# A change to a kernel

A Trainium2 kernel in raw Bass for eight cores. Each change is traced through the code before it is run; then its result is given, and at the end why.

## The inputs

From the reference program:

~~~python
D_MODEL = 1024
BATCH = 8
SEQ = 4096
DEPTH = 1
CHUNK = 64
Q_BLOCK = 128
N_MEM = 256
HEAD_DIM = 64
A_HEADS = 4
A_QK_DIM = HEAD_DIM
A_V_DIM = 2 * HEAD_DIM
B_HEADS = 8
B_DIM = HEAD_DIM
B_LEFT_CHUNKS = 8
B_BAND = B_LEFT_CHUNKS + 1
REL_CLIP = 128
C_HEADS = 4
C_DIM = 128
D_FF = 2816
ROPE_THETA = 10000.0
EPS = 1e-6
NEG = -1e30
N_BRANCH = 3
A_Q = A_HEADS * 2 * A_QK_DIM
A_V = A_HEADS * A_V_DIM
B_W = B_HEADS * B_DIM
C_W = C_HEADS * C_DIM
BRANCH_W = 512
IN_COLS = 2 * A_Q + A_V + 3 * B_W + C_W
def setup_inputs(seed: int = 0) -> dict:
    key = jax.random.key(seed)
    ks = iter(jax.random.split(key, 40))
    L, D, F = DEPTH, D_MODEL, D_FF
    def w(shape, fan_in):
        return jax.random.normal(next(ks), shape, jnp.float32) * (fan_in ** -0.5)
    def gain(shape):
        return 1.0 + 0.01 * jax.random.normal(next(ks), shape, jnp.float32)
    def small(shape, s):
        return s * jax.random.normal(next(ks), shape, jnp.float32)
    return {
        "x": jax.random.normal(next(ks), (BATCH, SEQ, D), jnp.float32),
        "mem": jax.random.normal(next(ks), (BATCH, N_MEM, D), jnp.float32),
        "ffn1_norm": gain((L, D)),
        "ffn1_wg": w((L, D, F), D),
        "ffn1_wu": w((L, D, F), D),
        "ffn1_wd": w((L, F, D), F),
        "mix_norm": gain((L, D)),
        "w_in": w((L, D, IN_COLS), D),
        "a_q_norm": gain((L, A_QK_DIM)),
        "a_k_norm": gain((L, A_QK_DIM)),
        "a_lambda": small((L, 4, A_QK_DIM), 0.1),
        "a_sub_norm": gain((L, A_V_DIM)),
        "b_q_norm": gain((L, B_DIM)),
        "b_k_norm": gain((L, B_DIM)),
        "b_rel_bias": small((L, B_HEADS, 2 * REL_CLIP + 1), 0.1),
        "mem_norm": gain((L, D)),
        "w_mem_kv": w((L, D, 2 * C_W), D),
        "c_q_norm": gain((L, C_DIM)),
        "c_k_norm": gain((L, C_DIM)),
        "w_gate": w((L, D, N_BRANCH * D), D),
        "b_gate": small((L, N_BRANCH * D), 0.01),
        "w_branch": w((L, N_BRANCH, BRANCH_W, D), BRANCH_W),
        "w_out": w((L, D, D), D),
        "ffn2_norm": gain((L, D)),
        "ffn2_wg": w((L, D, F), D),
        "ffn2_wu": w((L, D, F), D),
        "ffn2_wd": w((L, F, D), F),
        "final_norm": gain((L, D)),
    }
~~~

## The kernel

This version passes the check below. Parts that the changes do not touch are left out, as marked.

~~~python
import math
from contextlib import ExitStack
import numpy as np
import concourse.bass as bass
import concourse.mybir as mybir
from concourse.bass_utils import run_bass_kernel_spmd
F32 = mybir.dt.float32
BF16 = mybir.dt.bfloat16
AF = mybir.ActivationFunctionType
ALU = mybir.AluOpType
AX = mybir.AxisListType.X
D = 1024
SEQ = 4096
NMEM = 256
DFF = 2816
NFC = DFF // 128
T = 512
EPS = 1e-6
NSLOT = 4
SLOTW = 4096
LA = 6
LAMBDA_INIT = 0.8 - 0.6 * math.exp(-0.3 * 0)
PV_FFN1, PV_MIX, PV_FFN2, PV_FIN, PV_MEMN = 0, 8, 16, 24, 32
PV_BG = 40
PV_AQ, PV_AK, PV_ASUB, PV_BQ, PV_BK, PV_CQ, PV_CK = 64, 65, 66, 67, 68, 69, 70
PV_SUBROW = 72
PV_LAM = 200
AVW = 130
NPV = PV_LAM + 256
CM_INV1024, CM_BD64, CM_C128, CM_ONES, CM_IDENT, CM_ROT, CM_MASKA, CM_ONESL, CM_ONESR, CM_SEL0, CM_SEL1 = range(11)
NCM = 11
NEG = -30000.0
SM_NEGLAM, SM_GSUB, SM_EPS, SM_ONE = 0, 1, 2, 8
CSCALE = 128.0 ** -0.5
def _fm(w, c0, cw=128):
    k = w.shape[0]
    nk = k // 128
    return np.ascontiguousarray(
        w[:, c0:c0 + cw].reshape(nk, 128, cw).transpose(1, 0, 2).reshape(128, nk * cw))
def build_units():
    units = []
    units.append(("mk", 4096))
    units.append(("mv", 4096))
    for f in (1, 2):
        for i in range(11):
            units.append((f"ffn{f}_up{i}", 4096))
        for dc in range(8):
            units.append((f"ffn{f}_dn{dc}", NFC * 128))
        if f == 1:
            for nm in ("ak", "av", "aq", "bk", "bv", "bq", "cq"):
# ... lines 51 to 63 left out
UNITS, UOFF, WALLW = build_units()
# ... lines 65 to 104 left out
    def colmajor(v):
        return v.reshape(8, 128).T
# ... lines 107 to 161 left out
    def then_inc(self, sem, value=1):
        return self
    def wait_ge(self, sem, value):
        return self
    def matmul(self, *a, **k):
        return self
    def activation(self, *a, **k):
        return self
    def copy(self, *a, **k):
        return self
    def mul(self, *a, **k):
        return self
    def tensor_tensor(self, *a, **k):
        return self
    def scalar_tensor_tensor(self, *a, **k):
        return self
    def tensor_scalar(self, *a, **k):
        return self
    def tensor_copy(self, *a, **k):
        return self
    def reciprocal(self, *a, **k):
        return self
    def reduce_sum(self, *a, **k):
        return self
    def memset(self, *a, **k):
        return self
    def dma_start(self, *a, **k):
        return self
class Waits:
    def __init__(self, e):
        self.e = e
        self.seen = {}
    def wait_ge(self, name, sem, value):
        if value > self.seen.get(name, 0):
            self.seen[name] = value
            self.e.wait_ge(sem, value)
class Values:
    def __init__(self):
        self.sem = {}
        self.names = []
        self.value = {}
        self.bank = {}
        self.dry = True
        self.restart()
    def restart(self):
        self.count = {}
        self.tenants = [0] * 8
    def _sem(self, name):
        if self.dry and name not in self.names:
            self.names.append(name)
        return self.sem.get(name)
    def sig(self, name, *key):
        n = self.count[name] = self.count.get(name, 0) + 1
        assert self.dry or self.value[(name, *key)] == n
        self.value[(name, *key)] = n
        return self._sem(name), 1
    def dsig(self, name, *key):
        n = self.count[name] = self.count.get(name, 0) + 16
        assert self.dry or self.value[(name, *key)] == n
        self.value[(name, *key)] = n
        return self._sem(name), 16
    def at(self, name, *key):
        return name, self._sem(name), (self.value.get((name, *key), 1) if self.dry else self.value[(name, *key)])
    def vacant(self, key, bank):
        n = self.tenants[bank]
        assert self.dry or self.bank[key] == (bank, n)
        self.bank[key] = (bank, n)
        self.tenants[bank] += 1
        return f"free{bank}", self._sem(f"free{bank}"), n
    def filled(self, key):
        return self.sig(f"full{self.bank[key][0]}", key)
    def full(self, key):
        return self.at(f"full{self.bank[key][0]}", key)
    def release(self, key):
        return self._sem(f"free{self.bank[key][0]}"), 1
    def released(self, key):
        b, n = self.bank.get(key, (0, 0))
        return f"free{b}", self._sem(f"free{b}"), n + 1
class Rotation:
    def __init__(self, banks):
        self.n = 0
        self.over(banks)
    def over(self, banks):
        self.banks = list(banks)
        return self
    def take(self):
        b = self.banks[self.n % len(self.banks)]
        self.n += 1
        return b
JOBS = [(nm, i) for nm in ("ak", "av", "aq", "bk", "bv", "bq", "cq") for i in range(4)]
ROPED = ("ak", "aq")
TOKEN_MAJOR = ("av", "bv")
FM = [i for i, (nm, _) in enumerate(JOBS) if nm not in TOKEN_MAJOR]
RP = [i for i, (nm, _) in enumerate(JOBS) if nm in ROPED]
JOB = {j: i for i, j in enumerate(JOBS)}
JOB_CM = {"ak": CM_BD64, "aq": CM_BD64, "bk": CM_BD64, "bq": CM_BD64, "cq": CM_C128}
JOB_PV = {"ak": PV_AK, "aq": PV_AQ, "bk": PV_BK, "bq": PV_BQ, "cq": PV_CQ}
def build_program(S=SEQ, debug=False):
    NT = S // T
    NKB = S // 128
    nc = bass.Bass("TRN2", target_bir_lowering=False)
    xT = nc.dram_tensor("xT", [D, S], F32, kind="ExternalInput").ap()
    memT = nc.dram_tensor("memT", [D, NMEM], F32, kind="ExternalInput").ap()
    wall = nc.dram_tensor("wall", [128, WALLW], F32, kind="ExternalInput").ap()
    pvec_d = nc.dram_tensor("pvec", [128, NPV], F32, kind="ExternalInput").ap()
    cmat_d = nc.dram_tensor("cmat", [128, NCM * 128], F32, kind="ExternalInput").ap()
    cos_d = nc.dram_tensor("cosT", [128, S], F32, kind="ExternalInput").ap()
    sin_d = nc.dram_tensor("sinT", [128, S], F32, kind="ExternalInput").ap()
    btab_d = nc.dram_tensor("btab", [128, 8, 640], F32, kind="ExternalInput").ap()
    outT = nc.dram_tensor("outT", [D, S], F32, kind="ExternalOutput").ap()
    scr = nc.dram_tensor("scr", [128, WALLW], BF16, kind="Internal").ap()
    es = ExitStack()
    def sb(name, shape, dt):
        return es.enter_context(nc.sbuf_tensor(name, shape, dt))
    akT = sb("akT", [128, 4, S], BF16)
    avc = sb("avc", [128, NKB, 4, AVW], BF16)
    bkT = sb("bkT", [128, 4, 1024], BF16)
    bvc = sb("bvc", [128, 8, 512], BF16)
    x_sb = sb("x_sb", [128, 8, T], F32)
    hT = sb("hT", [128, 8, T], BF16)
    U = sb("U", [128, 24, T], BF16)
    wring = sb("wring", [128, NSLOT, SLOTW], BF16)
    cos_sb = sb("cos_sb", [128, T], F32)
    sin_sb = sb("sin_sb", [128, T], F32)
    BT = sb("BT", [128, 8, 640], BF16)
    mkT = sb("mkT", [128, 4, NMEM], BF16)
    mvc = sb("mvc", [128, 2, 512], BF16)
    cm = sb("cm", [128, NCM, 128], BF16)
    pv = sb("pv", [128, NPV], F32)
    sm = sb("sm", [128, 16], F32)
    smb = sb("smb", [128, 24], F32)
    asm = sb("asm", [128, 16], F32)
    sqh = sb("sqh", [128, 2, T], BF16)
    ftmp = sb("ftmp", [128, 6, T], F32)
    etmp = sb("etmp", [128, 6, T], BF16)
    qn = sb("qn", [128, 2, T], BF16)
    ps = [es.enter_context(nc.psum_tensor(f"psb{i}", [128, 512], F32)) for i in range(8)]
    def hid(fc):
        return U[:, fc, :]
    def C(i, m=128):
        return cm[:, i, 0:m]
    def aqT(h):
        return U[:, h, :]
    def bqT(c):
        return U[:, 4 + c, :]
    def cqT(h):
        return U[:, 8 + h, :]
    def oT(n, k):
        return U[:, 12 + 4 * n + k, :]
    def yT(k):
        return U[:, k, :]
    Uf = U[:, 8:24, :].bitcast(F32).rearrange("p (k a) c -> p k (a c)", a=2)
    xflat = x_sb[:, :, :].rearrange("p a b -> p (a b)")
    rn = ftmp[:, 5, :]
    eps_ap = sm[:, SM_EPS:SM_EPS + 1]
    oraw = ftmp[:, 0:3, :].rearrange("p a b -> p (a b)")[:, 0:1032].rearrange("p (a c) -> p a c", c=129)
    odiff = ftmp[:, 5, :].rearrange("p (a c) -> p a c", c=128)
    osqr = oraw[:, 0:4, 0:128]
    onorm = sqh[:, 0, :].rearrange("p (a c) -> p a c", c=128)
    gsub_row = pv[:, PV_SUBROW:PV_SUBROW + 128]
    one_ap = sm[:, SM_ONE:SM_ONE + 1]
    def gain(col):
        return pv[:, col:col + 1]
    def job_dst(t, nm, i):
        if nm == "ak":
            return akT[:, i, t * T:(t + 1) * T]
        if nm == "aq":
            return aqT(i)
        if nm == "bk":
            return bkT[:, i, (t % 2) * T:(t % 2) * T + T]
        if nm == "bq":
            return bqT(i)
        if nm == "cq":
            return cqT(i)
        if nm == "av":
            return avc[:, t * 4 + i, :, 0:128]
        return bvc[:, (t * 4 + i) % 8, :]
    per_tile = [f"ffn1_up{i}" for i in range(11)] + [f"ffn1_dn{dc}" for dc in range(8)]
    per_tile += ["in_ak", "in_av", "in_aq", "in_bk", "in_bv", "in_bq", "in_cq"]
    for dc in range(8):
        per_tile.append(f"gate{dc}")
        if dc % 2 == 0:
            per_tile.append(f"br{dc // 2}")
    per_tile += ["wo0", "wo1"]
    per_tile += [f"ffn2_up{i}" for i in range(11)] + [f"ffn2_dn{dc}" for dc in range(8)]
    stream = ["mk", "mv"] + per_tile * NT
    PT = len(per_tile)
    UIDX = {nm: k for k, (nm, w) in enumerate(UNITS)}
    unit_end = {}
    V = Values()
    sig, dsig, at = V.sig, V.dsig, V.at
    vacant, filled, full, release, released = V.vacant, V.filled, V.full, V.release, V.released
    NORM_GAIN = (PV_FFN1, PV_MIX, PV_FFN2, PV_FIN)
    def b_blocks(t):
        return list(range(max(0, 4 * t - 4), 4 * t + 4))
    def b_cols(t, j):
        qlo, qhi = max(j, 4 * t), min(j + 4, 4 * t + 3)
        return qlo, qhi, (qlo - 4 * t) * 128, (qhi - 4 * t + 1) * 128
    def bank_of(key):
        return ps[V.bank[key][0]]
    def tick(tails):
        for g in list(tails):
            if next(g, "end") == "end":
                tails.remove(g)
    def pe_program(e):
        q = Waits(e)
        pos = [0]
        def unit(name):
            i = pos[0]
            assert stream[i] == name, (stream[i], name)
            pos[0] += 1
            q.wait_ge(*at(f"w{i % NSLOT}", i))
            return i
        def Wv(i, off, n):
            return wring[:, i % NSLOT, off:off + n]
        def stat_mm(t, n, kc, square):
            key = ("st", t, n)
            if kc == 0:
                q.wait_ge(*vacant(key, 7))
            mm = e.matmul(ps[7][:, :], C(CM_INV1024), square, start=(kc == 0), stop=(kc == 7), skip_group_check=True)
            if kc == 7:
                mm.then_inc(*filled(key))
            else:
                mm.then_inc(*sig("statmm", t, n, kc))
        def memory():
            nb = Rotation(range(8))
            q.wait_ge(*at("cm"))
            key = ("ms",)
            q.wait_ge(*vacant(key, b := nb.take()))
            for kc in range(8):
                q.wait_ge(*at("msq", kc // 4))
                mm = e.matmul(ps[b][:, 0:NMEM], C(CM_INV1024), U[:, kc, 0:NMEM], start=(kc == 0), stop=(kc == 7))
            mm.then_inc(*filled(key))
            i = unit("mk")
            for h in range(4):
                key = ("mk", h)
                q.wait_ge(*vacant(key, b := nb.take()))
                for kc in range(8):
                    q.wait_ge(*at("mh", kc))
                    mm = e.matmul(ps[b][:, 0:NMEM], Wv(i, (h * 8 + kc) * 128, 128), hT[:, kc, 0:NMEM],
                                  start=(kc == 0), stop=(kc == 7))
                mm.then_inc(*filled(key))
                key = ("mkst", h)
                q.wait_ge(*vacant(key, b := nb.take()))
                q.wait_ge(*at("mksq", h))
                e.matmul(ps[b][:, 0:NMEM], C(CM_C128), sqh[:, h % 2, 0:NMEM], start=True, stop=True).then_inc(*filled(key))
            unit_end[i] = ("mk", 3)
            i = unit("mv")
            for mb in range(2):
                key = ("mv", mb)
                q.wait_ge(*vacant(key, b := nb.take()))
                for kc in range(8):
                    mm = e.matmul(ps[b][:, :], hT[:, kc, mb * 128:(mb + 1) * 128], Wv(i, kc * 512, 512),
                                  start=(kc == 0), stop=(kc == 7))
                mm.then_inc(*filled(key))
            unit_end[i] = ("mv", 1)
        def ffn(t, f):
            nb = Rotation(range(7))
            n_in, n_out = (0, 1) if f == 1 else (2, 3)
            for fc in range(NFC):
                if fc % 2 == 0:
                    i = unit(f"ffn{f}_up{fc // 2}")
                for part in range(2):
                    key = ("gu"[part], t, f, fc)
                    q.wait_ge(*vacant(key, b := nb.take()))
                    for kc in range(8):
                        q.wait_ge(*at("h", t, n_in, kc))
                        mm = e.matmul(ps[b][:, :], Wv(i, ((2 * (fc % 2) + part) * 8 + kc) * 128, 128), hT[:, kc, :],
                                      start=(kc == 0), stop=(kc == 7))
                    mm.then_inc(*filled(key))
                unit_end[i] = key
            for dc in range(8):
                i = unit(f"ffn{f}_dn{dc}")
                key = ("dn", t, f, dc)
                q.wait_ge(*vacant(key, b := nb.take()))
                for fc in range(NFC):
                    q.wait_ge(*released(("u", t, f, fc)))
                    mm = e.matmul(ps[b][:, :], Wv(i, fc * 128, 128), hid(fc), start=(fc == 0), stop=(fc == NFC - 1))
                mm.then_inc(*filled(key))
                unit_end[i] = key
                if dc >= 1:
                    q.wait_ge(*at("xsq", t, n_out, dc - 1))
                    stat_mm(t, n_out, dc - 1, U[:, 22 + (dc - 1) % 2, :])
            q.wait_ge(*at("xsq", t, n_out, 7))
            stat_mm(t, n_out, 7, U[:, 23, :])
        def projections(t):
            nb = Rotation(range(8))
            slot = {}
            for step in range(len(JOBS) + 2):
                if step < len(JOBS):
                    nm, ci = JOBS[step]
                    if ci == 0:
                        slot[nm] = unit(f"in_{nm}")
                    i = slot[nm]
                    key = ("pj", t, step)
                    q.wait_ge(*vacant(key, b := nb.take()))
                    for kc in range(8):
                        q.wait_ge(*at("h", t, 1, kc))
                        if nm in TOKEN_MAJOR:
                            mm = e.matmul(ps[b][:, :], hT[:, kc, ci * 128:(ci + 1) * 128], Wv(i, kc * 512, 512),
                                          start=(kc == 0), stop=(kc == 7))
                        else:
                            mm = e.matmul(ps[b][:, :], Wv(i, (ci * 8 + kc) * 128, 128), hT[:, kc, :],
                                          start=(kc == 0), stop=(kc == 7))
                    mm.then_inc(*filled(key))
                    unit_end[i] = key
                if step - 1 in FM:
                    key = ("hs", t, step - 1)
                    q.wait_ge(*vacant(key, b := nb.take()))
                    q.wait_ge(*at("hsq", t, step - 1))
                    e.matmul(ps[b][:, :], C(JOB_CM[JOBS[step - 1][0]]), sqh[:, FM.index(step - 1) % 2, :],
                             start=True, stop=True).then_inc(*filled(key))
                if step - 2 in RP:
                    key = ("rt", t, step - 2)
                    q.wait_ge(*vacant(key, b := nb.take()))
                    q.wait_ge(*released(("pj", t, step - 2)))
                    e.matmul(ps[b][:, :], C(CM_ROT), qn[:, RP.index(step - 2) % 2, :],
                             start=True, stop=True).then_inc(*filled(key))
        def a_tail(t, h, nb):
            for _ in range(11):
                yield
            key = ("otr", t, h)
            q.wait_ge(*vacant(key, b := nb.take()))
            q.wait_ge(*at("onorm", t, h))
            for qb in range(4):
                mm = e.matmul(ps[b][:, qb * 128:qb * 128 + 128], onorm[:, qb, :], C(CM_IDENT), start=(qb == 0),
                              stop=(qb == 3), skip_group_check=True)
            mm.then_inc(*filled(key))
            yield
        def attention_a(t, tails, nb):
            nkb = 4 * t + 4
            order = [(h, j) for h in range(4) for j in range(nkb)]
            q.wait_ge(*at("vones"))
            def weighted(n):
                h, j = order[n]
                qb0 = max(j - 4 * t, 0)
                if j == 0:
                    for x in range(3):
                        q.wait_ge(*vacant(("ao", t, h, x), x))
                if j >= 4 * t:
                    q.wait_ge(*released(("pj", t, JOB["av", j - 4 * t])))
                for comp in range(2):
                    E = etmp[:, (2 * n + comp) % 6, :]
                    q.wait_ge(*released(("aS", t, h, j, comp)))
                    for qb in range(qb0, 4):
                        g = 4 * comp + qb
                        mm = e.matmul(ps[g // 3][:, (g % 3) * 129:(g % 3) * 129 + 129], E[:, qb * 128:qb * 128 + 128],
                                      avc[:, j, h, 0:129], start=(j == 0 and g % 3 == 0), stop=(j == nkb - 1),
                                      skip_group_check=True)
                mm.then_inc(*sig("apv", t, h, j))
            for n, (h, j) in enumerate(order):
                q.wait_ge(*at("rope", t, JOB["aq", h]))
                q.wait_ge(*at("rope", t, JOB["ak", h]))
                c0 = max(j - 4 * t, 0) * 128
                diag = j >= 4 * t
                bs = []
                for comp in range(2):
                    q.wait_ge(*vacant(("aS", t, h, j, comp), b := nb.take()))
                    bs.append(b)
                for comp in range(2):
                    rows = slice(comp * 64, comp * 64 + 64)
                    mm = e.matmul(ps[bs[comp]][:, c0:T], akT[rows, h, j * 128:(j + 1) * 128], aqT(h)[rows, c0:T],
                                  start=True, stop=not diag, skip_group_check=True)
                    if diag:
                        mm = e.matmul(ps[bs[comp]][:, c0:c0 + 128], C(CM_IDENT), C(CM_MASKA), start=False,
                                      stop=True, skip_group_check=True)
                    mm.then_inc(*filled(("aS", t, h, j, comp)))
                if n >= 2:
                    weighted(n - 2)
                tick(tails)
                if j == nkb - 1:
                    while tails:
                        tick(tails)
                    g = a_tail(t, h, nb)
                    next(g)
                    tails.append(g)
            weighted(len(order) - 2)
            weighted(len(order) - 1)
        def attention_b(t, tails, nb):
            nb.over((4, 5, 6, 7))
            js = b_blocks(t)
            for cc in range(4):
                bo = (cc % 2) * 2
                q.wait_ge(*vacant(("bO", t, cc), bo))
                q.wait_ge(*vacant(("bs", t, cc), bo + 1))
                q.wait_ge(*released(("pj", t, JOB["bq", cc])))
                q.wait_ge(*released(("pj", t, JOB["bk", cc])))
                q.wait_ge(*released(("pj", t, JOB["bv", 3])))
                for half in range(2):
                    rows = slice(half * 64, half * 64 + 64)
                    hb = 2 * cc + half
                    def weighted(k):
                        j = js[k]
                        _, _, c0, c1 = b_cols(t, j)
                        E = etmp[:, ((cc * 2 + half) * len(js) + k) % 6, c0:c1]
                        q.wait_ge(*at("bE", t, cc, half, j))
                        e.matmul(ps[bo][rows, c0:c1], bvc[:, j % 8, hb * 64:(hb + 1) * 64], E, start=(k == 0),
                                 stop=(k == len(js) - 1), skip_group_check=True, tile_position=(0, half * 64))
                        e.matmul(ps[bo + 1][rows, c0:c1], C(CM_ONES, 64), E, start=(k == 0),
                                 stop=(k == len(js) - 1), skip_group_check=True,
                                 tile_position=(0, half * 64)).then_inc(*sig("bpv", t, cc, half, j))
                    for k, j in enumerate(js):
                        _, _, c0, c1 = b_cols(t, j)
                        key = ("bS", t, cc, half, j)
                        q.wait_ge(*vacant(key, b := nb.take()))
                        e.matmul(ps[b][:, c0:c1], bkT[rows, cc, (j % 8) * 128:(j % 8 + 1) * 128], bqT(cc)[rows, c0:c1],
                                 start=True, stop=True).then_inc(*filled(key))
                        tick(tails)
                        if k >= 2:
                            weighted(k - 2)
                    weighted(len(js) - 2)
                    weighted(len(js) - 1)
            while tails:
                tick(tails)
        def attention_c(t):
            nb = Rotation((4, 5, 6, 7))
            for h in range(4):
                bo = (h % 2) * 2
                q.wait_ge(*released(("pj", t, JOB["cq", h])))
                q.wait_ge(*released(("mk", h)))
                q.wait_ge(*released(("mv", 1)))
                for mb in range(2):
                    key = ("cS", t, h, mb)
                    q.wait_ge(*vacant(key, b := nb.take()))
                    e.matmul(ps[b][:, :], mkT[:, h, mb * 128:(mb + 1) * 128], cqT(h),
                             start=True, stop=True).then_inc(*filled(key))
                q.wait_ge(*vacant(("cO", t, h), bo))
                q.wait_ge(*vacant(("cs", t, h), bo + 1))
                for mb in range(2):
                    E = etmp[:, (2 * h + mb) % 6, :]
                    q.wait_ge(*released(("cS", t, h, mb)))
                    e.matmul(ps[bo][:, :], mvc[:, mb, h * 128:(h + 1) * 128], E, start=(mb == 0), stop=(mb == 1))
                    mm = e.matmul(ps[bo + 1][:, :], C(CM_ONES), E, start=(mb == 0), stop=(mb == 1))
                    mm.then_inc(*sig("cpv", t, h, mb))
        def gates(t):
            nb = Rotation(range(7))
            for dc in range(8):
                i = unit(f"gate{dc}")
                if dc % 2 == 0:
                    ib = unit(f"br{dc // 2}")
                for n in range(3):
                    key = ("pg", t, dc, n)
                    q.wait_ge(*vacant(key, b := nb.take()))
                    for kc in range(8):
                        mm = e.matmul(ps[b][:, :], Wv(i, (n * 8 + kc) * 128, 128), hT[:, kc, :],
                                      start=(kc == 0), stop=(kc == 7))
                    mm.then_inc(*filled(key))
                unit_end[i] = key
                for n in range(3):
                    key = ("pb", t, dc, n)
                    q.wait_ge(*vacant(key, b := nb.take()))
                    for kc in range(4):
                        if n == 0:
                            q.wait_ge(*released(("otr", t, kc)))
                        else:
                            q.wait_ge(*released((("bO", "cO")[n - 1], t, kc)))
                        mm = e.matmul(ps[b][:, :], Wv(ib, (((dc % 2) * 3 + n) * 4 + kc) * 128, 128), oT(n, kc),
                                      start=(kc == 0), stop=(kc == 3))
                    mm.then_inc(*filled(key))
                unit_end[ib] = key
            for dc in range(8):
                if dc % 4 == 0:
                    i = unit(f"wo{dc // 4}")
                key = ("po", t, dc)
                q.wait_ge(*vacant(key, b := nb.take()))
                for kc in range(8):
                    q.wait_ge(*at("y", t, kc))
                    mm = e.matmul(ps[b][:, :], Wv(i, ((dc % 4) * 8 + kc) * 128, 128), yT(kc),
                                  start=(kc == 0), stop=(kc == 7))
                mm.then_inc(*filled(key))
                unit_end[i] = key
                if dc >= 1:
                    q.wait_ge(*at("xsq", t, 2, dc - 1))
                    stat_mm(t, 2, dc - 1, U[:, 22 + (dc - 1) % 2, :])
            q.wait_ge(*at("xsq", t, 2, 7))
            stat_mm(t, 2, 7, U[:, 23, :])
        memory()
        for t in range(NT):
            for kc in range(8):
                q.wait_ge(*at("x0sq" + "ad"[kc % 2], t, kc))
                stat_mm(t, 0, kc, U[:, kc, :])
            ffn(t, 1)
            projections(t)
            tails, nb = [], Rotation((3, 4, 5, 6, 7))
            attention_a(t, tails, nb)
            attention_b(t, tails, nb)
            attention_c(t)
            gates(t)
            ffn(t, 2)
    def act_program(e):
        q = Waits(e)
        def setup():
            q.wait_ge(*at("lamsum", 1))
            e.activation(out=sm[:, 6:8], in_=sm[:, 4:6], func=AF.Exp).then_inc(*sig("lamexp"))
            for hh in range(2):
                q.wait_ge(*at("bt", hh))
                stg = xflat[:, 0:2560].rearrange("p (h c) -> p h c", h=4)
                e.mul(out=BT[:, hh * 4:(hh + 1) * 4, :], in_=stg, mul=8.0).then_inc(*sig("btcopy", hh))
            q.wait_ge(*at("btmask", 1))
            e.activation(out=BT[:, :, :], in_=BT[:, :, :], func=AF.Exp, scale=0.125).then_inc(*sig("btexp"))
        def rstd(out, p, key, name, *event):
            e.activation(out=out, in_=p, func=AF.Ln, bias=eps_ap, scale=1.0).then_inc(*release(key))
            q.wait_ge(*released(key))
            e.activation(out=out, in_=out, func=AF.Exp, scale=-0.5).then_inc(*sig(name, *event))
        def memory():
            q.wait_ge(*at("memx"))
            for g in range(2):
                e.activation(out=U[:, 4 * g:4 * g + 4, 0:NMEM], in_=x_sb[:, 4 * g:4 * g + 4, 0:NMEM],
                             func=AF.Square, scale=1.0).then_inc(*sig("msq", g))
            q.wait_ge(*at("ones"))
            q.wait_ge(*full(("ms",)))
            rstd(rn[:, 0:NMEM], bank_of(("ms",))[:, 0:NMEM], ("ms",), "mr")
            for h in range(4):
                key = ("mk", h)
                q.wait_ge(*full(key))
                e.activation(out=sqh[:, h % 2, 0:NMEM], in_=bank_of(key)[:, 0:NMEM], func=AF.Square,
                             scale=1.0).then_inc(*sig("mksq", h))
                q.wait_ge(*full(("mkst", h)))
                if h >= 2:
                    q.wait_ge(*released(("mk", h - 2)))
                rstd(ftmp[:, h % 2, 0:NMEM], bank_of(("mkst", h))[:, 0:NMEM], ("mkst", h), "mkr", h)
            for mb in range(2):
                q.wait_ge(*full(("mv", mb)))
                e.copy(out=mvc[:, mb, :], in_=bank_of(("mv", mb))[:, :]).then_inc(*release(("mv", mb)))
        def x_square(t, n, dc, key):
            q.wait_ge(*released(key))
            if dc >= 2:
                q.wait_ge(*at("statmm", t, n, dc - 2))
            e.activation(out=U[:, 22 + dc % 2, :], in_=x_sb[:, dc, :], func=AF.Square,
                         scale=1.0).then_inc(*sig("xsq", t, n, dc))
        def norm(t, n):
            key = ("st", t, n)
            q.wait_ge(*full(key))
            if n > 0:
                q.wait_ge(*at("h", t, n - 1, 7))
# ... lines 697 to 699 left out
        def ffn(t, f):
            for fc in range(NFC):
                sg = ftmp[:, fc % 3, :]
                if fc >= 3:
                    q.wait_ge(*released(("u", t, f, fc - 3)))
                q.wait_ge(*full(("g", t, f, fc)))
                e.activation(out=sg, in_=bank_of(("g", t, f, fc))[:, :], func=AF.Exp,
                             scale=-1.0).then_inc(*sig("sig1", t, f, fc))
                q.wait_ge(*at("sig1", t, f, fc))
                e.activation(out=sg, in_=sg, func=AF.Ln, bias=one_ap, scale=1.0).then_inc(*sig("sig2", t, f, fc))
                q.wait_ge(*at("sig2", t, f, fc))
                e.activation(out=sg, in_=sg, func=AF.Exp, scale=-1.0).then_inc(*sig("sig3", t, f, fc))
            n = 1 if f == 1 else 3
            for dc in range(8):
                x_square(t, n, dc, ("dn", t, f, dc))
            norm(t, n)
        def projections(t):
            for step in range(len(JOBS) + 1):
                if step < len(JOBS):
                    nm, ci = JOBS[step]
                    key = ("pj", t, step)
                    q.wait_ge(*full(key))
                    if nm == "av":
                        e.copy(out=job_dst(t, nm, ci),
                               in_=bank_of(key)[:, :].rearrange("p (a c) -> p a c", c=128)).then_inc(*release(key))
                    elif nm == "bv":
                        e.copy(out=job_dst(t, nm, ci), in_=bank_of(key)[:, :]).then_inc(*release(key))
                    else:
                        m = FM.index(step)
                        if m >= 2:
                            q.wait_ge(*full(("hs", t, FM[m - 2])))
                        e.activation(out=sqh[:, m % 2, :], in_=bank_of(key)[:, :], func=AF.Square,
                                     scale=1.0).then_inc(*sig("hsq", t, step))
                if step - 1 in FM:
                    m = FM.index(step - 1)
                    q.wait_ge(*full(("hs", t, step - 1)))
                    if m >= 2:
                        q.wait_ge(*released(("pj", t, FM[m - 2])))
                    rstd(ftmp[:, m % 2, :], bank_of(("hs", t, step - 1))[:, :], ("hs", t, step - 1), "hr", t, step - 1)
        def a_tail(t, h):
            yield
            yield
            yield
            if h >= 1:
                q.wait_ge(*released(("otr", t, h - 1)))
            q.wait_ge(*at("apv", t, h, 4 * t + 3))
            e.copy(out=oraw[:, 6:8, :], in_=ps[2][:, 0:258].rearrange("p (a c) -> p a c", c=129)).then_inc(
                *release(("ao", t, h, 2)))
            for _ in range(5):
                yield
            q.wait_ge(*at("oss", t, h))
            e.activation(out=asm[:, 12:16], in_=asm[:, 8:12], func=AF.Ln, bias=eps_ap,
                         scale=1.0 / 128).then_inc(*sig("oln", t, h))
            q.wait_ge(*at("oln", t, h))
            e.activation(out=asm[:, 12:16], in_=asm[:, 12:16], func=AF.Exp, scale=-0.5).then_inc(*sig("or", t, h))
            yield
        def attention_a(t, tails):
            nkb = 4 * t + 4
            for h in range(4):
                for j in range(nkb):
                    c0 = max(j - 4 * t, 0) * 128
                    if h * nkb + j >= 3:
                        ph, pj = divmod(h * nkb + j - 3, nkb)
                        q.wait_ge(*at("apv", t, ph, pj))
                    for comp in range(2):
                        key = ("aS", t, h, j, comp)
                        q.wait_ge(*full(key))
                        e.activation(out=etmp[:, ((h * nkb + j) * 2 + comp) % 6, c0:T], in_=bank_of(key)[:, c0:T],
                                     func=AF.Exp, scale=0.125).then_inc(*release(key))
                    tick(tails)
                while tails:
                    tick(tails)
                g = a_tail(t, h)
                next(g)
                tails.append(g)
        def b_tail(t, cc):
            rb = ftmp[:, 3 + cc % 2, :]
            q.wait_ge(*at("bpv", t, cc, 1, 4 * t + 3))
            if cc >= 2:
                q.wait_ge(*released(("bO", t, cc - 2)))
            e.activation(out=rb, in_=ps[(cc % 2) * 2 + 1][:, :], func=AF.Ln, scale=1.0).then_inc(*release(("bs", t, cc)))
            yield
            q.wait_ge(*released(("bs", t, cc)))
            e.activation(out=rb, in_=rb, func=AF.Exp, scale=-1.0).then_inc(*sig("br", t, cc))
            yield
        def attention_b(t, tails):
            js = b_blocks(t)
            order = [(cc, half, j) for cc in range(4) for half in range(2) for j in js]
            for n, (cc, half, j) in enumerate(order):
                _, _, c0, c1 = b_cols(t, j)
                key = ("bS", t, cc, half, j)
                if n >= 6:
                    q.wait_ge(*at("bpv", t, *order[n - 6]))
                q.wait_ge(*full(key))
                e.activation(out=etmp[:, n % 6, c0:c1], in_=bank_of(key)[:, c0:c1], func=AF.Exp,
                             scale=0.125).then_inc(*release(key))
                tick(tails)
                if half == 1 and j == js[-1]:
                    g = b_tail(t, cc)
                    next(g)
                    tails.append(g)
            while tails:
                tick(tails)
        def attention_c(t):
            for h in range(4):
                rc = ftmp[:, h % 2, :]
                for mb in range(2):
                    key = ("cS", t, h, mb)
                    if h == 3:
                        q.wait_ge(*at("cpv", t, 0, mb))
                    q.wait_ge(*full(key))
                    e.activation(out=etmp[:, (2 * h + mb) % 6, :], in_=bank_of(key)[:, :], func=AF.Exp,
                                 scale=CSCALE).then_inc(*release(key))
                q.wait_ge(*at("cpv", t, h, 1))
                if h >= 2:
                    q.wait_ge(*released(("cO", t, h - 2)))
                e.activation(out=rc, in_=ps[(h % 2) * 2 + 1][:, :], func=AF.Ln, scale=1.0).then_inc(*release(("cs", t, h)))
                q.wait_ge(*released(("cs", t, h)))
                e.activation(out=rc, in_=rc, func=AF.Exp, scale=-1.0).then_inc(*sig("cr", t, h))
        def gates(t):
            for dc in range(8):
                for n in range(3):
                    key = ("pg", t, dc, n)
                    gf = ftmp[:, n, :]
                    if n < 2:
                        q.wait_ge(*released(("cO", t, 2 + n)))
                    q.wait_ge(*full(key))
                    e.activation(out=gf, in_=bank_of(key)[:, :], func=AF.Exp, bias=smb[:, dc * 3 + n:dc * 3 + n + 1],
                                 scale=-1.0).then_inc(*release(key))
                    q.wait_ge(*released(key))
                    e.activation(out=gf, in_=gf, func=AF.Ln, bias=one_ap, scale=1.0).then_inc(*sig("gate2", t, dc, n))
                    if dc >= 2:
                        q.wait_ge(*at("y", t, dc - 2))
                    q.wait_ge(*at("gate2", t, dc, n))
                    e.activation(out=etmp[:, (dc * 3 + n) % 6, :], in_=gf, func=AF.Exp,
                                 scale=-1.0).then_inc(*sig("gate3", t, dc, n))
            for dc in range(8):
                x_square(t, 2, dc, ("po", t, dc))
            norm(t, 2)
        setup()
        memory()
        for t in range(NT):
            for kc in range(0, 8, 2):
                q.wait_ge(*at(f"xl{kc // 4}", t))
                e.activation(out=U[:, kc, :], in_=x_sb[:, kc, :], func=AF.Square,
                             scale=1.0).then_inc(*sig("x0sqa", t, kc))
            norm(t, 0)
            ffn(t, 1)
# ... lines 848 to 854 left out
    def dve_program(e):
# ... lines 856 to 879 left out
        def memory():
# ... lines 881 to 884 left out
            for h in range(4):
                q.wait_ge(*at("mkr", h))
                e.scalar_tensor_tensor(out=mkT[:, h, :], in0=bank_of(("mk", h))[:, 0:NMEM], scalar=gain(PV_CK),
                                       in1=ftmp[:, h % 2, 0:NMEM], op0=ALU.mult,
                                       op1=ALU.mult).then_inc(*release(("mk", h)))
        def norm(t, n):
            q.wait_ge(*at("r", t, n))
            if n == 0 and t == 0:
                q.wait_ge(*full(("mv", 1)))
            for kc in range(8):
                dst = hT[:, kc, :] if n < 3 else Uf[:, kc, :]
                e.scalar_tensor_tensor(out=dst, in0=x_sb[:, kc, :], scalar=gain(NORM_GAIN[n] + kc), in1=rn,
                                       op0=ALU.mult, op1=ALU.mult).then_inc(*sig("h", t, n, kc))
        def ffn(t, f):
            for fc in range(NFC):
                sg = ftmp[:, fc % 3, :]
                kg, ku = ("g", t, f, fc), ("u", t, f, fc)
                q.wait_ge(*at("sig3", t, f, fc))
                e.tensor_tensor(out=sg, in0=sg, in1=bank_of(kg)[:, :], op=ALU.mult).then_inc(*release(kg))
                q.wait_ge(*full(ku))
                q.wait_ge(*released(kg))
                if f == 1 and fc == 8 and t > 0:
                    q.wait_ge(*at("st", t - 1))
                e.tensor_tensor(out=hid(fc), in0=sg, in1=bank_of(ku)[:, :], op=ALU.mult).then_inc(*release(ku))
            for dc in range(8):
                key = ("dn", t, f, dc)
                q.wait_ge(*full(key))
                e.scalar_tensor_tensor(out=x_sb[:, dc, :], in0=bank_of(key)[:, :], scalar=0.5, in1=x_sb[:, dc, :],
                                       op0=ALU.mult, op1=ALU.add).then_inc(*release(key))
            norm(t, 1 if f == 1 else 3)
        def projections(t):
            for step in range(len(JOBS) + 2):
                if step - 1 in FM:
                    nm, ci = JOBS[step - 1]
                    m = FM.index(step - 1)
                    key = ("pj", t, step - 1)
                    dst = job_dst(t, nm, ci)
                    if nm in ROPED:
                        k = RP.index(step - 1)
                        dst = qn[:, k % 2, :]
                        if k >= 2:
                            q.wait_ge(*full(("rt", t, RP[k - 2])))
                            q.wait_ge(*at("t1", t, RP[k - 2]))
                    q.wait_ge(*at("hr", t, step - 1))
                    e.scalar_tensor_tensor(out=dst, in0=bank_of(key)[:, :], scalar=gain(JOB_PV[nm]),
                                           in1=ftmp[:, m % 2, :], op0=ALU.mult, op1=ALU.mult).then_inc(*release(key))
                if step - 2 in RP:
                    i = step - 2
                    nm, ci = JOBS[i]
                    t1, t2 = ftmp[:, 2 + RP.index(i) % 2, :], ftmp[:, 4, :]
                    key = ("rt", t, i)
                    q.wait_ge(*at("sin", t))
                    q.wait_ge(*full(key))
                    if RP.index(i) >= 1:
                        q.wait_ge(*at("rope", t, RP[RP.index(i) - 1]))
                    e.tensor_tensor(out=t2, in0=bank_of(key)[:, :], in1=sin_sb[:, :], op=ALU.mult).then_inc(*release(key))
                    q.wait_ge(*at("t1", t, i))
                    q.wait_ge(*released(key))
                    e.tensor_tensor(out=job_dst(t, nm, ci), in0=t1, in1=t2, op=ALU.add).then_inc(*sig("rope", t, i))
        def a_tail(t, h):
            q.wait_ge(*at("apv", t, h, 4 * t + 3))
            for x in range(2):
                e.tensor_copy(out=oraw[:, 3 * x:3 * x + 3, :],
                              in_=ps[x][:, 0:387].rearrange("p (a c) -> p a c", c=129)).then_inc(*release(("ao", t, h, x)))
            for x in range(3):
                q.wait_ge(*released(("ao", t, h, x)))
            e.reciprocal(out=asm[:, 0:8], in_=oraw[:, :, 128]).then_inc(*sig("orec", t, h))
            q.wait_ge(*at("orec", t, h))
            e.tensor_scalar(out=asm[:, 4:8], in0=asm[:, 4:8], scalar1=sm[:, SM_NEGLAM:SM_NEGLAM + 1], scalar2=None,
                            op0=ALU.mult).then_inc(*sig("olam", t, h))
            q.wait_ge(*at("olam", t, h))
            e.tensor_tensor(out=oraw[:, :, 0:128], in0=oraw[:, :, 0:128],
                            in1=asm[:, 0:8].unsqueeze(2).to_broadcast([128, 8, 128]), op=ALU.mult).then_inc(*sig("osc", t, h))
            q.wait_ge(*at("osc", t, h))
            e.tensor_tensor(out=odiff, in0=oraw[:, 0:4, 0:128], in1=oraw[:, 4:8, 0:128],
                            op=ALU.add).then_inc(*sig("od", t, h))
            q.wait_ge(*at("od", t, h))
            e.tensor_tensor(out=osqr, in0=odiff, in1=odiff, op=ALU.mult).then_inc(*sig("osq", t, h))
            q.wait_ge(*at("osq", t, h))
            e.reduce_sum(out=asm[:, 8:12], in_=osqr, axis=AX).then_inc(*sig("oss", t, h))
            for _ in range(9):
                yield
            q.wait_ge(*at("or", t, h))
            for qb in range(4):
                mm = e.scalar_tensor_tensor(out=onorm[:, qb, :], in0=odiff[:, qb, :], scalar=asm[:, 12 + qb:13 + qb],
                                            in1=gsub_row, op0=ALU.mult, op1=ALU.mult)
            mm.then_inc(*sig("onorm", t, h))
            yield
            yield
            yield
            key = ("otr", t, h)
            q.wait_ge(*full(key))
            e.tensor_copy(out=oT(0, h), in_=bank_of(key)[:, :]).then_inc(*release(key))
            yield
        def attention_a(t, tails):
            for h in range(4):
                for j in range(4 * t + 4):
                    tick(tails)
                while tails:
                    tick(tails)
                g = a_tail(t, h)
                next(g)
                tails.append(g)
# ... lines 988 to 994 left out
        def attention_b(t, tails):
            js = b_blocks(t)
            order = [(cc, half, j) for cc in range(4) for half in range(2) for j in js]
            for n, (cc, half, j) in enumerate(order):
                qlo, qhi, c0, c1 = b_cols(t, j)
                E = etmp[:, n % 6, c0:c1]
                q.wait_ge(*at("btexp"))
                q.wait_ge(*released(("bS", t, cc, half, j)))
                e.tensor_tensor(out=E, in0=E, in1=BT[:, 2 * cc + half, (qlo - j) * 128:(qhi - j + 1) * 128],
                                op=ALU.mult).then_inc(*sig("bE", t, cc, half, j))
                tick(tails)
                if half == 1 and j == js[-1]:
                    g = b_tail(t, cc)
                    next(g)
                    tails.append(g)
            while tails:
                tick(tails)
        def attention_c(t):
            for h in range(4):
                q.wait_ge(*at("cr", t, h))
                e.tensor_tensor(out=oT(2, h), in0=ps[(h % 2) * 2][:, :], in1=ftmp[:, h % 2, :],
                                op=ALU.mult).then_inc(*release(("cO", t, h)))
        def gates(t):
            fa, fb = ftmp[:, 3, :], ftmp[:, 4, :]
            for dc in range(8):
                for n in range(3):
                    key = ("pb", t, dc, n)
                    q.wait_ge(*at("gate3", t, dc, n))
                    q.wait_ge(*full(key))
                    if n == 0 and dc >= 1:
                        q.wait_ge(*at("y", t, dc - 1))
                    if n == 2:
                        q.wait_ge(*at("ysum", t, dc))
                    e.tensor_tensor(out=(fa, fb, fb)[n], in0=etmp[:, (dc * 3 + n) % 6, :], in1=bank_of(key)[:, :],
                                    op=ALU.mult).then_inc(*release(key))
                    if n == 1:
                        q.wait_ge(*released(("pb", t, dc, 0)))
                        q.wait_ge(*released(key))
                        e.tensor_tensor(out=fa, in0=fa, in1=fb, op=ALU.add).then_inc(*sig("ysum", t, dc))
                q.wait_ge(*released(key))
                e.tensor_tensor(out=yT(dc), in0=fa, in1=fb, op=ALU.add).then_inc(*sig("y", t, dc))
            for dc in range(8):
                key = ("po", t, dc)
                q.wait_ge(*full(key))
                e.tensor_tensor(out=x_sb[:, dc, :], in0=bank_of(key)[:, :], in1=x_sb[:, dc, :],
                                op=ALU.add).then_inc(*release(key))
            norm(t, 2)
# ... lines 1042 to 1124 left out
    dry = Dry()
    for program in (pe_program, act_program, dve_program, pool_program, sp_program):
        program(dry)
    V.dry = False
    V.restart()
    for name in V.names:
        V.sem[name] = es.enter_context(nc.semaphore(f"s_{name}"))
    block = es.enter_context(nc.Block())
    @block.tensor
    def _(e):
        pe_program(e)
    @block.scalar
    def _(e):
        act_program(e)
    @block.vector
    def _(e):
        dve_program(e)
    @block.gpsimd
    def _(e):
        pool_program(e)
    @block.sync
    def _(e):
        sp_program(e)
# ... lines 1148 to 1167 left out
def kernel(**inputs):
    x = np.asarray(inputs["x"])
    B, S, _ = x.shape
# ... lines 1171 to 1179 left out
~~~

## The check

Each version is built for the chip and then run in the instruction-level simulator with its race detector on. The run must end, and the outputs must be finite and agree with the reference within bounds. A version can fail by a data race, a semaphore race, a deadlock, NaN or inf, wrong values, a read of memory that it has not written, or a refusal by the build. The simulator fills memory that was never written with NaN and refuses most reads of bytes that still belong to an earlier tile.

## Change 1, to the kernel above

~~~diff
--- before.py
+++ after.py
@@ -26,6 +26,7 @@
 PV_SUBROW = 72
 PV_LAM = 200
 AVW = 130
+BVW = 66
 NPV = PV_LAM + 256
 CM_INV1024, CM_BD64, CM_C128, CM_ONES, CM_IDENT, CM_ROT, CM_MASKA, CM_ONESL, CM_ONESR, CM_SEL0, CM_SEL1 = range(11)
 NCM = 11
@@ -206,6 +207,7 @@
     def restart(self):
         self.count = {}
         self.tenants = [0] * 8
+        self.need = [(b, 0) for b in range(8)]
     def _sem(self, name):
         if self.dry and name not in self.names:
             self.names.append(name)
@@ -223,11 +225,16 @@
     def at(self, name, *key):
         return name, self._sem(name), (self.value.get((name, *key), 1) if self.dry else self.value[(name, *key)])
     def vacant(self, key, bank):
-        n = self.tenants[bank]
-        assert self.dry or self.bank[key] == (bank, n)
-        self.bank[key] = (bank, n)
+        b, n = self.need[bank]
+        self.bank[key] = (bank, self.tenants[bank])
         self.tenants[bank] += 1
-        return f"free{bank}", self._sem(f"free{bank}"), n
+        self.need[bank] = (bank, self.tenants[bank])
+        return f"free{b}", self._sem(f"free{b}"), n
+    def beside(self, key, bank):
+        b, n = self.need[bank]
+        first, k = self.bank[key]
+        self.need[bank] = (first, k + 1)
+        return f"free{b}", self._sem(f"free{b}"), n
     def filled(self, key):
         return self.sig(f"full{self.bank[key][0]}", key)
     def full(self, key):
@@ -295,7 +302,8 @@
     ftmp = sb("ftmp", [128, 6, T], F32)
     etmp = sb("etmp", [128, 6, T], BF16)
     qn = sb("qn", [128, 2, T], BF16)
-    ps = [es.enter_context(nc.psum_tensor(f"psb{i}", [128, 512], F32)) for i in range(8)]
+    psall = es.enter_context(nc.psum_tensor("psall", [128, 8, 512], F32))
+    ps = [psall[:, i, :] for i in range(8)]
     def hid(fc):
         return U[:, fc, :]
     def C(i, m=128):
@@ -310,6 +318,7 @@
         return U[:, 12 + 4 * n + k, :]
     def yT(k):
         return U[:, k, :]
+    eb = etmp[:, :, :].rearrange("p (s h) c -> p s h c", h=2)
     Uf = U[:, 8:24, :].bitcast(F32).rearrange("p (k a) c -> p k (a c)", a=2)
     xflat = x_sb[:, :, :].rearrange("p a b -> p (a b)")
     rn = ftmp[:, 5, :]
@@ -350,7 +359,7 @@
     unit_end = {}
     V = Values()
     sig, dsig, at = V.sig, V.dsig, V.at
-    vacant, filled, full, release, released = V.vacant, V.filled, V.full, V.release, V.released
+    vacant, beside, filled, full, release, released = V.vacant, V.beside, V.filled, V.full, V.release, V.released
     NORM_GAIN = (PV_FFN1, PV_MIX, PV_FFN2, PV_FIN)
     def b_blocks(t):
         return list(range(max(0, 4 * t - 4), 4 * t + 4))
@@ -502,7 +511,7 @@
                     q.wait_ge(*released(("pj", t, JOB["av", j - 4 * t])))
                 for comp in range(2):
                     E = etmp[:, (2 * n + comp) % 6, :]
-                    q.wait_ge(*released(("aS", t, h, j, comp)))
+                    q.wait_ge(*released(("aS", t, h, j)))
                     for qb in range(qb0, 4):
                         g = 4 * comp + qb
                         mm = e.matmul(ps[g // 3][:, (g % 3) * 129:(g % 3) * 129 + 129], E[:, qb * 128:qb * 128 + 128],
@@ -514,25 +523,24 @@
                 q.wait_ge(*at("rope", t, JOB["ak", h]))
                 c0 = max(j - 4 * t, 0) * 128
                 diag = j >= 4 * t
-                bs = []
-                for comp in range(2):
-                    q.wait_ge(*vacant(("aS", t, h, j, comp), b := nb.take()))
-                    bs.append(b)
+                key = ("aS", t, h, j)
+                q.wait_ge(*vacant(key, b := nb.take()))
+                q.wait_ge(*beside(key, b + 1))
                 for comp in range(2):
                     rows = slice(comp * 64, comp * 64 + 64)
-                    mm = e.matmul(ps[bs[comp]][:, c0:T], akT[rows, h, j * 128:(j + 1) * 128], aqT(h)[rows, c0:T],
+                    mm = e.matmul(ps[b + comp][:, c0:T], akT[rows, h, j * 128:(j + 1) * 128], aqT(h)[rows, c0:T],
                                   start=True, stop=not diag, skip_group_check=True)
                     if diag:
-                        mm = e.matmul(ps[bs[comp]][:, c0:c0 + 128], C(CM_IDENT), C(CM_MASKA), start=False,
+                        mm = e.matmul(ps[b + comp][:, c0:c0 + 128], C(CM_IDENT), C(CM_MASKA), start=False,
                                       stop=True, skip_group_check=True)
-                    mm.then_inc(*filled(("aS", t, h, j, comp)))
+                mm.then_inc(*filled(key))
                 if n >= 2:
                     weighted(n - 2)
                 tick(tails)
                 if j == nkb - 1:
                     while tails:
                         tick(tails)
-                    g = a_tail(t, h, nb)
+                    g = a_tail(t, h, Rotation((3,)))
                     next(g)
                     tails.append(g)
             weighted(len(order) - 2)
@@ -642,9 +650,9 @@
                 stat_mm(t, 0, kc, U[:, kc, :])
             ffn(t, 1)
             projections(t)
-            tails, nb = [], Rotation((3, 4, 5, 6, 7))
+            tails, nb = [], Rotation((4, 6))
             attention_a(t, tails, nb)
-            attention_b(t, tails, nb)
+            attention_b(t, tails, Rotation((4, 5, 6, 7)))
             attention_c(t)
             gates(t)
             ffn(t, 2)
@@ -761,11 +769,11 @@
                     if h * nkb + j >= 3:
                         ph, pj = divmod(h * nkb + j - 3, nkb)
                         q.wait_ge(*at("apv", t, ph, pj))
-                    for comp in range(2):
-                        key = ("aS", t, h, j, comp)
-                        q.wait_ge(*full(key))
-                        e.activation(out=etmp[:, ((h * nkb + j) * 2 + comp) % 6, c0:T], in_=bank_of(key)[:, c0:T],
-                                     func=AF.Exp, scale=0.125).then_inc(*release(key))
+                    key = ("aS", t, h, j)
+                    q.wait_ge(*full(key))
+                    b = V.bank.get(key, (0, 0))[0]
+                    e.activation(out=eb[:, (h * nkb + j) % 3, :, c0:T], in_=psall[:, b:b + 2, c0:T],
+                                 func=AF.Exp, scale=0.125).then_inc(*release(key))
                     tick(tails)
                 while tails:
                     tick(tails)
~~~

### Trace

1. The diff, hunk by hunk.
 - `BVW = 66`: a new constant, with no printed user.
 - `restart`: adds `self.need`, one (semaphore bank, count) pair per PSUM bank.
 - `vacant`/`beside`: the wait now comes from `need[bank]`; `beside` makes bank b+1 follow `free{b}`.
 - `psall`: one PSUM tensor [128, 8, 512] fp32, with `ps[i]` as views of it.
 - `eb`: a [128, 3, 2, 512] view of `etmp`. `beside` is also bound as a local name.
 - PE `attention_a`: the two scores of a block share one key, on banks b and b+1, with one `filled`; `weighted` waits on that key.
 - The `a_tail` bank comes from `Rotation((3,))` instead of the shared `nb`.
 - The main loop uses `Rotation((4, 6))` for A and a fresh `Rotation((4, 5, 6, 7))` for B.
 - ACT `attention_a`: one Exp over both banks into `eb`, with one release.

2. `need` bookkeeping. Suppose bank 4 has had n tenants and bank 5 m when the first pair arrives. `vacant(key, 4)` waits free4 >= n, records (4, n) and sets `need[4] = (4, n+1)`. `beside(key, 5)` waits free5 >= m and sets `need[5] = (4, n+1)`. The third pair, on 4 again, waits free4 >= n+1 through both calls; `Waits` drops the repeat. Bank 5's next tenant of its own, a "bS" block, waits free4 >= n+1 or the later count left by the last pair, then gets (5, m), and its release takes free5 to m+1. `tenants[5]` is rightly not advanced by the pair. Bank 7, used by `stat_mm` and by the projections, goes the same way with free6. `restart` resets `need`, so the dry and real passes return equal values. The counts hold.

3. Is the single `filled` enough for two banks? Comp 0 uses rows 0:64 and comp 1 rows 64:128, into different banks, so the row-tile rule about a shared bank is not touched. `mm.then_inc(*filled(key))` sits on comp 1's last matmul. The Trainium skill's TensorE page states that matmuls start and complete in program order, row tiles included, and that an increment on the last one is sound. The Exp therefore sees both banks finished.

4. Is the Exp legal and in the right place? `psall[:, b:b+2, c0:T]` with b = 4 or 6 is [128, 2, 512-c0] across two banks; the Trainium skill's advanced page says that one instruction may read several PSUM banks. The output is `eb[:, n % 3, :, c0:T]`: slots 2(n%3) and 2(n%3)+1. PE reads slot (2n+comp) % 6. For n = 0, 1, 2 and 3 the pairs are 0/1, 2/3, 4/5 and 0/1, on both sides. The overwrite at n = 3 follows the kept ACT wait on `apv` of n-3 = 0. On the diagonal, both matmuls start at c0, so the columns c0:T that are read were all written.

5. `psall` is 8 × 2048 = 16384 bytes per partition, exactly PSUM's 16 KiB, the same total as the eight old tensors. Each matmul output lies in one 2 KiB view starting on a bank boundary if the tensor starts at zero, and nothing else is allocated in PSUM in the printed lines. `ps[g // 3][:, ...]` slices an AP, as `aqT(h)[rows, c0:T]` already does.

6. Progress in A's loop: at n = 2 the pair on bank 4 needs the release of n = 0. ACT's Exp for n = 0 depends only on its scores, already issued. `weighted(0)` comes afterwards. No cycle there.

7. Now the `a_tail` on bank 3. Question: who else holds bank 3 while a tail is pending? In `attention_a`, banks 0 to 2 hold "ao" and 4 to 7 the scores, so the tails of h = 0, 1, 2 find bank 3 free once the projection tenants are released. These tails are drained, at the latest, by `while tails` at the end of the next head. The tail of h = 3 is different: it is appended at the end of A, with `next(g)` called once, and goes on under `tick(tails)` in `attention_b`.

8. `attention_b` uses bank 3 itself: `bo = (cc % 2) * 2`, and `vacant(("bs", t, cc), bo + 1)` gives bank 3 for cc = 1 and 3. The order must be counted. `a_tail` has 11 bare yields, so call 1 stops at the first, call 11 at the eleventh, and call 12 executes `vacant(key, b := nb.take())`. Call 1 was at creation, so call 12 is tick 11 of `attention_b`.

9. At t = 0, `b_blocks(0)` is range(0, 4): four blocks. cc = 0 gives 2 halves × 4 = 8 ticks, that is calls 2 to 9. Then cc = 1 begins: `vacant(("bO", 0, 1), 2)` and `vacant(("bs", 0, 1), 3)`. Let "bs" be tenant k of bank 3; now `need[3] = (3, k+1)`. Half 0: k=0 tick is call 10, k=1 is call 11, k=2 is call 12. There the tail takes bank 3 and emits a wait for free3 >= k+1, a value larger than any seen before, so it is not dropped.

10. Who makes free3 reach k+1? Only the release of ("bs", 0, 1), in ACT `b_tail`: `q.wait_ge(*at("bpv", t, cc, 1, 4 * t + 3))` precedes the Ln with `release(("bs", t, cc))`. That "bpv" for cc = 1, half 1, j = 3 is incremented by a PE matmul issued after tick 11: half 0's `weighted` calls and all of half 1 still lie ahead. PE's stream stands at the wait on free3. ACT finishes the Exp for (1, 0, 2), since that score was issued before the tick, and then waits for the score of (1, 0, 3), which PE never issues. The cycle is PE → free3 → ACT → bpv → PE, with no timing in it.

11. Could the unseen lines break it? Part of DVE's `b_tail` is left out, but free3's count for "bs" is released by the printed ACT line, and an increment from elsewhere would not issue PE's missing matmuls. In the old code the tail drew from `nb` after `nb.over((4, 5, 6, 7))`, which kept it off bank 3.

12. Other tiles: at t = 1 there are eight blocks, so cc = 0 gives 16 ticks, and tick 11 falls before cc = 1 claims bank 3. The fault is confined to t = 0, the first tile run.

13. Weighing: the paired scores, the two-bank Exp and the `need` chain close. The certain fault is the bank 3 cycle in tile 0's `attention_b`, met on every schedule. The remaining doubt is a builder objection to the large PSUM tensor, for which no printed line gives a reason. The forecast is a deadlock.

Verdict before the run: it deadlocks (chance of passing: 3 in 100).

### Result

The version deadlocked.

~~~text
DeadlockException: Deadlock detected!
simulate(): machine quiescent with 5 timeline(s) still parked — deadlock:
  Core 0: ACT waits for PE, PE waits for ACT.
  Core 0: ACT is stuck at I-26366 (EventSemaphore, just before kernel.py:802): s_full7 (Sem120) is 12 and must be >= 13. PE I-1365 (Matmult, kernel.py:575) would add 1, but comes 10 instructions after I-1355, where PE is stuck; 212 more instructions would add to it.
  Core 0: PE is stuck at I-1355 (EventSemaphore, just before kernel.py:496): s_free3 (Sem111) is 18 and must be >= 19. ACT I-26379 (Activation, kernel.py:788) would add 1, but comes 13 instructions after I-26366, where ACT is stuck; 278 more instructions would add to it.
  Core 0: PL is stuck at I-41283 (EventSemaphore, just before kernel.py:1075): s_w0 (Sem104) is 128 and must be >= 144. SP I-41607 (DMACopy, kernel.py:1130) would add 16, but comes 1 instruction after I-41606, where SP is stuck; 110 more instructions would add to it.
  Core 0: DVE is stuck at I-35480 (EventSemaphore, just before kernel.py:1011): s_free7 (Sem119) is 12 and must be >= 13. ACT I-26367 (Activation, kernel.py:802) would add 1, but comes 1 instruction after I-26366, where ACT is stuck; 212 more instructions would add to it.
  Core 0: SP is stuck at I-41606 (EventSemaphore, just before kernel.py:1130): s_full2 (Sem110) is 17 and must be >= 18. PE I-1551 (Matmult, kernel.py:614) would add 1, but comes 196 instructions after I-1355, where PE is stuck; 232 more instructions would add to it.
~~~

## Trying a fix

Steps 9 and 10 found it: PE stands at s_free3, 18 of 19, in the tail of h = 3; ACT at s_full7, 12 of 13, for the next "bS" score. A repair must let that tail follow `nb.over((4, 5, 6, 7))`, while earlier tails keep bank 3.

~~~diff
--- before.py
+++ after.py
@@ -498,5 +498,5 @@
             mm.then_inc(*filled(key))
             yield
-        def attention_a(t, tails, nb):
+        def attention_a(t, tails, nb, tb):
             nkb = 4 * t + 4
             order = [(h, j) for h in range(4) for j in range(nkb)]
@@ -541,5 +541,5 @@
                     while tails:
                         tick(tails)
-                    g = a_tail(t, h, Rotation((3,)))
+                    g = a_tail(t, h, tb)
                     next(g)
                     tails.append(g)
@@ -651,7 +651,7 @@
             ffn(t, 1)
             projections(t)
-            tails, nb = [], Rotation((4, 6))
-            attention_a(t, tails, nb)
-            attention_b(t, tails, Rotation((4, 5, 6, 7)))
+            tails, nb, tb = [], Rotation((4, 6)), Rotation((3,))
+            attention_a(t, tails, nb, tb)
+            attention_b(t, tails, tb)
             attention_c(t)
             gates(t)
~~~

The pending tail and B's scores now draw from one rotation over banks 4 to 7, so "otr" waits only for an earlier score's release, which ACT can make. Tails of h = 0, 1, 2 still use bank 3 and drain inside A. The new risk is the handover of banks 5 and 7 from pairs to single tenants, where `need` carries free4 and free6; those counts close. A fault in later code, hidden so far, is the remaining doubt. Chance of passing: 90 in 100.

The patched version passed the check.

The run confirms that the whole program now ends, with no race reported (the patched version was not run on a chip). The patch cures the cycle and keeps the paired scores and the two-bank Exp; it adds no wait beyond bank order. One wording is too strong: "A repair must let that tail follow `nb.over((4, 5, 6, 7))`". A fixed `Rotation((4,))` for h = 3 would also avoid the claimed bank. The handover of banks 5 and 7 from pairs to single tenants is not a new risk of the patch either: change 1 already gave B's scores these banks, and its run had passed that handover before PE stopped. What the patch adds is that the tail of h = 3 takes a turn in B's rotation, which now starts at bank 7, since the three earlier tails have left `tb.n` at 3. No other printed place needs mending.

## Why change 1 failed

A wait may not need an increment that depends on later instructions of its own queue. The rule is in the code and confirmed by the message. Before the change, the shared `nb` kept the delayed tail on banks whose last tenants were scores already issued, which ACT's Exp could release. A chip would hang too; the Trainium skill's hang page lists unsatisfiable waits as a cause.

The trace in hindsight. One clause of step 11 is false, and the forecast does not rest on it. Steps 7 to 10 decided it. Step 10's ACT position, waiting for the score of (1, 0, 3), fits `s_full7`, since the twelfth take of (4, 5, 6, 7) is bank 7. The `order[n - 6]` wait it leaves unmentioned is met: order[5] is (0, 1, 1). Step 11 rightly names the old protection. The build doubt of step 13 is settled: the program reached the simulator, and the patched version, which leaves `psall` and the paired scores alone, passed. Step 11 also takes ACT's printed Ln as the release, and the message bears that out (I-26379). Its clause that an increment from elsewhere would not issue PE's missing matmuls is false: PE stands at `s_free3`, so any increment to 19 would let it pass that wait and go on towards them.

To carry over. When a delayed generator is moved to another PSUM bank, count its ticks into the next phase, for the smallest tile too, and check that no tenant which claimed that bank before that tick needs later instructions of the waiting queue for its release.
